# A change to a kernel

A Trainium2 kernel in raw Bass. Each change is traced through the code before it is run; then its result is given, and at the end why.

## The inputs

From the reference program:

~~~python
D_MODEL = 1024
BATCH = 1
SEQ = 256
DEPTH = 2
GRID_W = 64
CTX_LEN = 256
HEAD_DIM = 64
ATTN_WIDTH = D_MODEL // 2
N_Q_HEADS = ATTN_WIDTH // HEAD_DIM
N_KV_HEADS = N_Q_HEADS // 4
GQA_GROUP = N_Q_HEADS // N_KV_HEADS
KV_WIDTH = N_KV_HEADS * HEAD_DIM
POOL_WINDOWS = (2, 4, 8, 16)
N_POOL_GROUPS = len(POOL_WINDOWS)
POOL_WIDTH = D_MODEL // 4
POOL_GROUP = POOL_WIDTH // N_POOL_GROUPS
N_FOURIER_GROUPS = 4
FOURIER_WIDTH = D_MODEL // 4
FOURIER_GROUP = FOURIER_WIDTH // N_FOURIER_GROUPS
MIX_WIDTH = ATTN_WIDTH + POOL_WIDTH + FOURIER_WIDTH
Q_END = ATTN_WIDTH
K_END = Q_END + KV_WIDTH
KV_END = K_END + KV_WIDTH
POOL_END = KV_END + POOL_WIDTH
IN_WIDTH = POOL_END + FOURIER_WIDTH
D_FF = -(-8 * D_MODEL // (3 * 256)) * 256
Q_BLOCK = 128
ROPE_THETA = 10000.0
EPS = 1e-6
CONV_WIDTH = 512
CONV_K = 31
N_HEADS = 8
QK_DIM = 64
V_DIM = 2 * QK_DIM
ATTN_WIDTH_2 = N_HEADS * V_DIM
QK_COLS = N_HEADS * 2 * QK_DIM
D_FF_2 = 4 * D_MODEL
ROPE_BASE = 10000.0
CONV_OFF = 0
def setup_inputs(seed=0):
    out = dict(first_inputs(seed))
    for name, value in second_inputs(seed + 1).items():
        if name != "x":
            out[name + "_2"] = value
    return out
def setup_inputs(seed=0):
    import zlib
    import numpy as np
    out = dict(_drawn_inputs(seed))
    spreads = {}
    factors = {'b_ada': 2.813,
     'g_mix': 5.12,
     'g_ffn': 3.017,
     'q_gain': 8.0,
     'k_gain': 8.0,
     'pool_scale': 7.207,
     'norm1_g_2': 8.0,
     'b_gate_2': 64.0,
     'q_norm_g_2': 28.929,
     'k_norm_g_2': 25.067,
     'lam_q_2': 3.752,
     'lam_k_2': 3.771,
     'attn_norm_g_2': 64.0,
     'b_dw_2': 64.0,
     'conv_ln_g_2': 64.0,
     'conv_ln_b_2': 64.0,
     'norm2_g_2': 6.733}
    for name, (base, spread) in spreads.items():
        noise = np.random.default_rng([zlib.crc32(name.encode()), seed]).standard_normal(out[name].shape)
        drawn = base * np.exp(spread * noise) if base else spread * noise
        out[name] = __import__('jax').numpy.asarray(drawn.astype(out[name].dtype))
    for name, factor in factors.items():
        out[name] = (out[name] * factor).astype(out[name].dtype)
    return out
~~~

## The kernel

This version passes the check below. Parts that the changes do not touch are left out, as marked.

~~~python
from contextlib import ExitStack
import numpy as np
import concourse.bass as bass
from concourse import mybir
P = 128
F32 = mybir.dt.float32
F32R = mybir.dt.float32r
ALU = mybir.AluOpType
ACT = mybir.ActivationFunctionType
AX_X = mybir.AxisListType.X
D = 1024
KD = D // P
NX = 256
NT = 512
HD = 64
FF1 = 2816
FF2 = 4096
CONV_K = 31
PAD = CONV_K // 2
EPS = 1e-6
GRID_W = 64
WINDOWS = (2, 4, 8, 16)
PPAD = 8
RAW = 4
HL = 4
AHEAD = 3
UNIT = 1024
ADA_BANKS = 3
LAYERS = 4
LAM_INIT = [0.8 - 0.6 * float(np.exp(-0.3 * i)) for i in range(2)]
class Step:
    by_k = False
    def __init__(self, kind=None, i=None, number=None, layer=None, src=None, k0=None, nk=None, n=None, role=None, m=None,
                 gain=None, func=None, dst=None, dst_free=None, other=None, free=None, gate=None, wk0=None, tile=None,
                 k=None, ready=None, mat=None, q=None, slot=None, slot_free=None, norm_done=None, block=None, item=None,
                 bank=None, half=None, which=None, stream=None, what=None, idx=None, h=None, j=None, glu=None, ev=None,
                 first=None, qslot=None, kslot=None, vslot=None, c0=None, keys=None, steps=None, units=None,
                 blocks=None, place=None, total=None, psum=None, sq=None, r=None, made=None,
                 ox=None):
        self.kind, self.i, self.number, self.layer, self.src, self.k0 = kind, i, number, layer, src, k0
        self.nk, self.n, self.role, self.m, self.gain, self.func = nk, n, role, m, gain, func
        self.dst, self.dst_free, self.other, self.free, self.gate, self.wk0 = dst, dst_free, other, free, gate, wk0
        self.tile, self.k, self.ready, self.mat, self.q, self.slot = tile, k, ready, mat, q, slot
        self.slot_free, self.norm_done, self.block, self.item, self.bank, self.half = slot_free, norm_done, block, item, bank, half
        self.which, self.stream, self.what, self.idx, self.h, self.j = which, stream, what, idx, h, j
        self.glu, self.ev, self.first, self.qslot, self.kslot, self.vslot = glu, ev, first, qslot, kslot, vslot
        self.c0, self.keys, self.steps, self.units, self.blocks, self.place = c0, keys, steps, units, blocks, place
        self.total, self.psum, self.sq, self.r, self.made, self.ox = total, psum, sq, r, made, ox
VEC = {}
def _columns():
    at = 0
    for layer in range(LAYERS):
        first = layer < 2
        names = [("b_ada", 48), ("g1", 8), ("g2", 8), ("qg", 1), ("kg", 1)]
        names += [("pscale", 2)] if first else [("b_gate", 16), ("og", 1), ("b_dw", 4), ("ln_g", 4), ("ln_b", 4), ("w_dw", 4 * CONV_K)]
        for name, n in names:
            VEC[layer, name] = (at, at + n)
            at += n
    return at
NVEC = _columns()
def hidden_groups(layer):
    n = (FF1 if layer < 2 else FF2) // P
    return [list(range(a, min(a + 8, n))) for a in range(0, n, 8)]
def plan():
    steps, raw, blocks = [], [], []
    c = {}
    counts = {}
    last = {}
    used = {}
    def signal(name, n=1):
        c[name] = c.get(name, 0) + n
        return name, c[name]
    def take(resource, slots, release):
        n = used.get(resource, 0)
        used[resource] = n + 1
        slot = n % slots
        before = last.get((resource, slot))
        last[resource, slot] = release
        return slot, before
    def use_aux(s):
        s.aux_value = signal("aux_read")[1]
        s.aux_free = ("aux_read", s.aux_value - 1)
        s.rd = after("aux_read")
    def step(kind, **kw):
        s = Step(kind=kind, i=counts.get(kind, 0), **kw)
        counts[kind] = s.i + 1
        steps.append(s)
        return s
    def after(name):
        return name, c.get(name, 0)
    def wb(layer, mat, m, src, k0, nk, n, role, **kw):
        w = len(blocks)
        s = step("wb", number=w, layer=layer, src=src, k0=k0, nk=nk, n=n, role=role, m=m, **kw)
        blocks.append((mat, m, kw.get("wk0", 0), nk))
        s.src_ready = after("act_ready" if src == "act" else "mix_ready")
        release = {"q": "out_act", "v": "out_act", "pool": "out_act", "sg": "out_act", "sig": "out_act"}.get(role, "out_dve")
        rel = signal(release)
        s.out, s.out_free = take("out", 2, rel)
        s.rel = rel
        return s
    def finish_mix(s, n=1):
        s.mix = signal("mix_ready", n)
    def qk_block(layer, mat, m, n, gain):
        s = wb(layer, mat, m, "act", 0, KD, n, "q", gain=gain)
        s.sq_free = last.get(("sq", 0))
        s.qg, s.qg_free = take("qg", 2, None)
        return s
    def rstd(k, n, ready, mat="ones", sq="sq", q=None):
        s = step("rstd", k=k, n=n, ready=ready, mat=mat, sq=sq, q=q)
        use_aux(s)
        s.y_free = last.get(("y", 0))
        s.ms_free = after("rstd_done")
        if q:
            s.block = q.layer // 2
            s.exp_free = last.get(("exp", 0))
            s.turned = signal("turn_ready")
            signal("turn_read")
        return s
    def newton(r):
        s = step("newton", r=r, n=r.n)
        r.done = signal("rstd_done")
        last[r.sq, 0] = r.done
        return r
    def qk_norm(q):
        return rstd(HD, q.n, q.rel, "heads", q=q)
    def qk_finish(r, dst, slot, dst_free):
        q = r.q
        step("turn", q=q, block=q.layer // 2)
        newton(r)
        s = step("rope", q=q, n=q.n, dst=dst, slot=slot, dst_free=dst_free, norm_done=r.done, block=q.layer // 2)
        s.done = signal("qk_ready")
        last["qg", q.qg] = s.done
        last["y", 0] = s.done
        return s
    def scores(item):
        item.sc = signal("score_exp")
        _, item.sc_free = take("sc", 1, item.sc)
        last["exp", 0] = item.sc
        item.turn_free = after("turn_read")
        item.e, item.e_free = take("e", 2, None)
        item.s_done = signal("scores_done")
        last["qT", item.qslot] = item.s_done
        step("S", item=item)
    def normalize(item):
        item.p_ready = signal("p_ready")
        step("N", item=item)
    def turn_probs(item):
        s = step("T", item=item)
        s.pt = []
        for h in range(2 if item.first else 1):
            ev = signal("pt_read")
            pt, free = take("pt", 2 if item.first else 1, ev)
            pts, pts_free = take("pts", 2, None)
            s.pt.append(Step(bank=pt, free=free, ev=ev, slot=pts, slot_free=pts_free))
        last["e", item.e] = s.pt[-1].ev
        item.pt = s.pt
    def values(item):
        s = step("PV", item=item)
        item.pv_done = signal("pv_done")
        for p in item.pt:
            last["pts", p.slot] = item.pv_done
        s.pv_free = last.get(("pv", 0))
    def outputs(item):
        s = step("O", item=item)
        if item.first:
            s.hi = signal("lin_hi")
        else:
            s.o_free = last.get(("o", item.oslot))
        last["pv", 0] = signal("mix_ready") if item.first else signal("o_ready")
        item.o_done = last["pv", 0]
    def attend(items, fills):
        nonlocal before
        n = 2 * len(items)
        for j, item in enumerate(items):
            part = lambda k: [g for a in fills[k * len(fills) // n:(k + 1) * len(fills) // n] for g in [a()]]
            if before:
                turn_probs(before)
            scores(item)
            part(2 * j)
            normalize(item)
            if before:
                values(before)
            part(2 * j + 1)
            if before:
                outputs(before)
            before = item
    before = None
    def attend_last():
        nonlocal before
        turn_probs(before)
        values(before)
        outputs(before)
        before = None
    def transpose(src, made, v_slot, v_free):
        s = step("tt", src=src, n=made.n, ready=made.rel, slot=v_slot, slot_free=v_free)
        s.ev = signal("pt_read")
        s.pt, s.pt_free = take("pt", 2 if made.layer < 2 else 1, s.ev)
        last[src, 0] = s.ev
        return s
    def ada(layer, bank, half, k, psum="sc"):
        s = step("ada", layer=layer, bank=bank, half=half, k=k, psum=psum)
        s.used = signal("ada_used")
        raw.append(("ada", s))
        if (half, k) == (0, 0):
            s.sc_free = last.get(("sc", 0)) if psum == "sc" else last.get(("pt", 1))
        if (half, k) == (1, KD - 1):
            s.mods = signal("mods_read")
            last[("sc", 0) if psum == "sc" else ("pt", 1)] = s.mods
            signal("mods_ready")
        return s
    def ada_list(layer, banks=range(ADA_BANKS)):
        return [(layer, b, h, k) for b in banks for h in range(2) for k in range(KD)]
    def norm_square(m, n, ready):
        s = step("nacc", m=m, n=n, ready=ready)
        s.sq_done = signal("square_done")
        if m:
            s.acc = signal("square_added")
            s.qg, s.qg_free = take("qg", 2, s.acc)
        else:
            s.sq_free = last.get(("sq", 0))
        return s
# ... lines 222 to 234 left out
    def resid(layer, mat, m, k0, nk, n, gate, squares=False, **kw):
        s = wb(layer, mat, m, "mix", k0, nk, n, "resid", gate=gate, **kw)
        s.mods = ("mods_ready", layer * ADA_BANKS + (2 if gate == 16 else 3))
        return s
    def spread(main, fill):
        n = len(main)
        done = 0
        for j, f in enumerate(main):
            f()
            upto = (j + 1) * len(fill) // n
            for g in fill[done:upto]:
                g()
            done = upto
    def ffn(layer, n, fill, next_n):
        first = layer < 2
        todo = []
        groups = hidden_groups(layer)
        state = {}
        def up(g, j, tile, half):
            def go():
                if first:
                    if half == 0:
                        s = wb(layer, "w_gate", tile, "act", 0, KD, n, "sg", func=ACT.Silu)
                        s.qg, s.qg_free = take("sgl", 2, None)
                        state["sg"] = s
                        return
                    s = wb(layer, "w_up", tile, "act", 0, KD, n, "hid")
                    s.other = state["sg"]
                    last["sgl", s.other.qg] = s.rel
                else:
                    s = wb(layer, "w_mlp1", tile, "act", 0, KD, n, "sqr")
                    s.relu = signal("relu_done")
                    s.sg, s.sg_free = take("sgl", 2, s.rel)
                s.hf, s.hf_free = take("hf", 2, None)
                s.j = j
                s.mix_free = ("wb_done", state["down_end"]) if "down_end" in state else None
                s.mix_free = s.mix_free or ("wb_done", state.get("w_out_end", 0))
                s.hi = signal("hid_hi")
                finish_mix(s)
                last["hf", s.hf] = s.mix
            return go
        def down(g, m):
            def go():
                k0 = groups[g][0]
                s = resid(layer, "w_down", m, 0, len(groups[g]), n, 40, wk0=k0)
                s.by_k = True
                if m == KD - 1:
                    state["down_end"] = len(blocks)
                if g == len(groups) - 1 and next_n:
                    norm_square(m, next_n, s.rel)
            return go
        state["w_out_end"] = len(blocks)
        for g, tiles in enumerate(groups):
            for j, t in enumerate(tiles):
                todo.append(up(g, j, t, 0))
                if first:
                    todo.append(up(g, j, t, 1))
            todo += [down(g, m) for m in range(KD)]
        spread(todo, [lambda a=a: ada(*a) for a in fill])
    def q_items(first, qslot, kslot, vslot, tile, context, ready):
        out = []
        for stream in range(2 if context else 1):
            for qt in range(2):
                c0 = stream * NX + qt * P
                keys = (NX, NT) if stream else (0, NT)
                out.append(Step(first=first, qslot=qslot, kslot=kslot, vslot=vslot, tile=tile, c0=c0,
                                           keys=keys, ready=ready))
        return out
    def layer_first(layer, ada_head=()):
        both = layer == 0
# ... lines 305 to 309 left out
        held = {}
        def block(name, *args):
            def go():
                held[name] = qk_block(layer, *args) if name[0] in "kq" else w(*args[:-1], **args[-1])
            return go
        def turn_norm(name):
            def go():
                held[name, "r"] = qk_norm(held[name])
            return go
        def finish(name, dst, slot):
            def go():
                held[name, "done"] = qk_finish(held[name, "r"], dst, slot, last.get((dst, slot))).done
            return go
        four = [None, None]
        def four_block(i):
            def go():
                four[i] = w("w_fr", i, n, "v", dst="ff", dst_free=last.get(("ff", 0)))
            return go
        def four_transpose(i):
            def go():
                four[i].t = transpose("ff", four[i], ("ft", 0), last.get(("ft", 0)))
            return go
        def four_tokens(i, stream):
            def go():
                s = step("dft", stream=stream, ready=four[i].t.ev, free=last.get(("uc", 0)) if stream == 0 else None)
                use_aux(s)
                last["ft", 0] = s.rd
                four[i].u = s.rd
            return go
        def four_channels(i):
            def go():
                s = step("dfc", n=n, ready=four[i].u, free=last.get(("fd", 0)))
                use_aux(s)
                last["uc", 0] = s.rd
                four[i].f = s.rd
            return go
        made = {}
        def mix_linear(kind, i):
            def go():
                s = step("lin", what=kind, idx=i, n=n, ready=four[i].f if kind == "w_four" else made["windows"].done)
                s.layer = layer
                use_aux(s)
                s.hf, s.hf_free = take("lf", 1, None)
                s.hi = signal("lin_hi")
                s.tile = (4 if kind == "w_pool" else 6) + i
                if kind == "w_pool":
                    last["pd", 0] = s.rd
                else:
                    last["fd", 0] = s.rd
                made[kind, i] = s
            return go
        def mix_low(kind, i):
            def go():
                s = step("linlo", made=made[kind, i])
                finish_mix(s)
                last["lf", 0] = s.mix
            return go
        def pool_block(i):
            def go():
                made["pool", i] = w("w_pl", i, n, "pool", dst_free=last.get(("pu", 0)))
            return go
        def windows():
            pw = step("windows", n=n, ready=made["pool", 1].rel, free=last.get(("pd", 0)))
            pw.done = signal("windows_done")
            last["pu", 0] = pw.done
            made["windows"] = pw
        def v_turn():
            held["vt"] = transpose("vf", held["v"], ("v", 0), last.get(("v", 0))).ev
        head = [block("k", "w_k", 0, NT, "kg"),
                block("v", "w_v", 0, NT, "v", dict(dst="vf", dst_free=last.get(("vf", 0)))),
                turn_norm("k"), pool_block(0), v_turn, finish("k", "kT", 0), pool_block(1),
                block("q0", "w_q", 0, n, "qg"), windows, four_block(0), turn_norm("q0"), four_transpose(0), finish("q0", "qT", 0)]
        spread(head, ada_head)
        streams = range(2 if both else 1)
        work = [four_tokens(0, st) for st in streams] + [four_channels(0), mix_linear("w_four", 0), four_block(1),
                mix_low("w_four", 0), four_transpose(1)] + [four_tokens(1, st) for st in streams]
        work += [four_channels(1), mix_linear("w_four", 1), mix_linear("w_pool", 0)]
        work = work[:-1] + [mix_low("w_four", 1)] + work[-1:] + [mix_low("w_pool", 0), mix_linear("w_pool", 1), mix_low("w_pool", 1)]
        per = -(-len(work) // 4)
# ... lines 389 to 403 left out
    def layer_second(layer, ada_head=()):
        both = layer == 2
        n = NT if both else NX
        norm(layer, 1, NT)
        w = lambda mat, m, n, role, **kw: wb(layer, mat, m, "act", 0, KD, n, role, **kw)
        glu = []
        for t in range(4):
            g = w("w_cg", t, n, "sg", func=ACT.Sigmoid)
            g.qg, g.qg_free = take("sgl", 2, None)
            a = w("w_ca", t, n, "glu", other=g, free=last.get(("cz", 0)))
            last["sgl", g.qg] = a.rel
            glu.append(a)
        taps = [(t,) for t in range(CONV_K)]
        state = {"tap": 0}
        def conv_tap():
            if state["tap"] < CONV_K:
                s = step("tap", j=state["tap"], n=n, layer=layer, glu=glu[-1].rel)
                s.done = signal("tap_done", 4)
                state["tap"] += 1
        def conv_norm():
            s = step("lnm", n=n, layer=layer)
            s.sq_free = last.get(("sq", 0))
            s.sum = signal("ln_sum")
            s.taps = after("tap_done")
            use_aux(s)
            s.sqs = signal("ln_sq", 4)
            s.vs = signal("ln_sum")
            s.qg_free = [last.get(("qg", 0)), last.get(("qg", 1))]
            r = newton(rstd(512, n, s.vs))
            s = step("lnx", n=n, layer=layer, norm_done=r.done)
            s.x0 = c.get("ln_x", 0)
            signal("ln_x", 4)
            s.h0 = c.get("ln_h", 0)
            signal("ln_h", 4)
            finish_mix(s, 4)
            last["y", 0] = s.mix
            last["qg", 0] = last["qg", 1] = s.mix
        def gated(mat, gate_tile, m, k0, nk, role):
            g = w("w_gt", gate_tile, n, "sig", tile=gate_tile)
            g.qg, g.qg_free = take("qg", 2, None)
            y = wb(layer, mat, m, "mix", k0, nk, n, role, other=g)
            if role == "yattn":
                y.done = signal("s_done")
            last["qg", g.qg] = y.rel
        held = {}
        def head_work(h):
            def k_block():
                held["k", h] = qk_block(layer, "w_k", h, NT, "kg")
            def v_block():
                held["v", h] = w("w_v", h, NT, "v", dst="vf", dst_free=last.get(("vf", 0)))
            def q_block():
                held["q", h] = qk_block(layer, "w_q", h, n, "qg")
            def k_norm():
                held["k", h] = qk_norm(held["k", h])
            def q_norm():
                held["q", h] = qk_norm(held["q", h])
            def k_done():
                held["kr", h] = qk_finish(held["k", h], "kT", h % 2, last.get(("kT", h % 2)))
            def v_turn():
                held["vt", h] = transpose("vf", held["v", h], ("v", h % 2), last.get(("v", h % 2)))
            def q_done():
                held["qr", h] = qk_finish(held["q", h], "qT", h % 2, last.get(("qT", h % 2)))
            return [k_block, v_block, k_norm, v_turn, k_done, q_block, q_norm, q_done]
        def out_norm(h):
            def square():
                s = step("osq", n=n, slot=h % 2)
                s.ready = held["o", h]
                s.sq_free = last.get(("sqo", 0))
                s.done = signal("o_squared")
                held["os", h] = s.done
            def total():
                held["or", h] = rstd(P, n, held["os", h], sq="sqo")
            def scale():
                r = newton(held["or", h])
                s = step("ox", n=n, h=h, norm_done=r.done, layer=layer, slot=h % 2)
                s.x = signal("ox_ready")
                s.hi = signal("ox_hi")
                last["y", 0] = s.x
                s.mix_free = None if h < 4 else ("wb_done", state["yconv_end"])
                held["ox", h] = s
            def low():
                s = step("oxlo", ox=held["ox", h])
                finish_mix(s)
                last["o", h % 2] = s.mix
            return [square, total, scale, low]
        def tapped(fills):
            return [g for f in fills for g in (f, conv_tap)]
        ada_left = [lambda a=a: ada(*a, psum="pt") for a in ada_head]
        for f in head_work(0):
            f()
            conv_tap()
        for h in range(8):
            if h == 4:
                while state["tap"] < CONV_K:
                    conv_tap()
                conv_norm()
                for m in range(KD):
                    gated("w_conv_out", m, m, 4, 4, "yconv")
                state["yconv_end"] = len(blocks)
            its = q_items(False, h % 2, h % 2, h % 2, h, both, (held["kr", h].done, held["qr", h].done, held["vt", h].ev))
            for it in its:
                it.layer = layer
                it.oslot = h % 2
            def mark(h=h):
                held["o", h - 1] = after("o_ready")
            nxt = head_work(h + 1) if h < 7 else [lambda: None] * 8
            k_block, v_block, k_norm, v_turn, k_done, q_block, q_norm, q_done = nxt
            old = out_norm(h - 1) if h else [lambda: None] * 4
            fills = [[k_block], [v_block, k_norm, k_done]]
            late = [[old[0], q_block], [old[1], v_turn, old[2]], [q_norm], [old[3]], [q_done], []]
            if len(its) == 2:
                late = [[old[0], q_block, old[1], v_turn], [old[2], q_norm, old[3], q_done]]
            groups = fills + late
            ada_now = ada_left[:48 // 3] if h < 3 else []
            ada_left = ada_left[len(ada_now):]
            for j, g in enumerate(groups):
                g.append(conv_tap)
                a, b = j * len(ada_now) // len(groups), (j + 1) * len(ada_now) // len(groups)
                g += ada_now[a:b]
                if g[0] not in (k_block,):
                    g.append(conv_tap)
                if j == 2 and h:
                    g.insert(0, mark)
            attend(its, [lambda g=g: [f() for f in g] for g in groups])
            last["kT", h % 2] = after("scores_done")
            last["v", h % 2] = ("pv_done", c.get("pv_done", 0) + 1)
        attend_last()
        held["o", 7] = after("o_ready")
        for f in out_norm(7):
# ... lines 533 to 565 left out
    def split_upto(n):
        nonlocal w_at
        while w_at < min(n, len(blocks)):
            stream.append(("w", w_at))
            w_at += 1
# ... lines 571 to 592 left out
    return Step(steps=steps, units=units, blocks=blocks, place=place, total=c)
PLAN = plan()
def build(nc, xin, ctx2, vec, cvec, lamv, wsmall, const, stream, out):
    plan_ = PLAN
    steps, blocks, place = plan_.steps, plan_.blocks, plan_.place
    raw_entries = [e for e in plan_.units if e[0] != "ctx2"]
    with ExitStack() as ctx:
        def sb(name, shape, dt=F32):
            return ctx.enter_context(nc.sbuf_tensor(name, shape, dt))
        def bank(name):
            return ctx.enter_context(nc.psum_tensor(name, [P, 512], F32))
# ... lines 604 to 609 left out
        w_hi = sb("w_hi", [P, HL, UNIT], F32R)
        w_lo = sb("w_lo", [P, HL, UNIT], F32R)
# ... lines 612 to 627 left out
        sq = sb("sq", [P, NT])
# ... lines 629 to 637 left out
        outb = [bank("out0"), bank("out1")]
# ... lines 639 to 643 left out
        def part(n):
            at[0] += n
            return consts[:, at[0] - n:at[0]]
        ident, ones, heads = part(P), part(P), part(P)
# ... lines 648 to 667 left out
        sq_o = spare[:, 0:NT]
        o_rows = [o_t[:, :], spare[:, NT:2 * NT]]
        ada_turn = stage[:, 4336:4848]
        turned = scb[1][:, 0:NX]
        def col(layer, name, j=0, n=1):
            a = VEC[layer, name][0] + j
            return vecs[:, a:a + n]
# ... lines 675 to 679 left out
        S = {n: ctx.enter_context(nc.semaphore(n)) for n in names}
        landed = [ctx.enter_context(nc.semaphore(f"landed{j}")) for j in range(RAW)]
        block = ctx.enter_context(nc.Block())
        def wait(eng, what):
            if what is not None and what[1] > 0:
                eng.wait_ge(S[what[0]], what[1])
        def wait_landed(eng, r):
            eng.wait_ge(landed[r % RAW], 16 * (r // RAW + 1))
        def halves(n):
            return range(n // NX)
        last_block = len(blocks)
        @block.sync
        def _(sp):
# ... lines 693 to 697 left out
            for kind, what in plan_.units:
# ... lines 699 to 706 left out
                if r >= RAW:
                    before = raw_entries[r - RAW]
                    if before[0] == "w":
                        sp.wait_ge(S["lo_ready"], before[1] + 1)
                    else:
                        sp.wait_ge(S["ada_used"], before[1].used[1])
# ... lines 713 to 717 left out
            for s in steps[-KD:]:
                wait(sp, s.rel)
                sp.dma_start(out[s.m * P:(s.m + 1) * P, :], x[:, s.m, 0:NX]).then_inc(S["stored"], 16)
            sp.wait_ge(S["stored"], 16 * KD)
        @block.tensor
        def _(pe):
            seen = {"act": 0, "mix": 0}
            def need(src, name, value):
                if value > seen[src]:
                    seen[src] = value
                    pe.wait_ge(S[name], value)
            for s in steps:
                if s.kind == "lam":
                    pe.wait_ge(S["const_in"], 16)
                    pe.wait_ge(S["lam_ready"], 1)
                    nc.tensor.matmul(pvb[:, 0:4], ones[0:HD, :], lam_prod[:, :], start=True, stop=True).then_inc(S["lam_ready"], 1)
                elif s.kind == "ada":
                    if (s.half, s.k) == (0, 0):
# ... lines 736 to 740 left out
                    ada_bank = scb[0] if s.psum == "sc" else ptb[1]
                    u = raw[:, s.r % RAW, :].rearrange("p (m q j) -> p q m j", q=4, j=32)
                    for q in range(4):
                        ins = nc.tensor.matmul(ada_bank[32 * q:32 * q + 2, s.half * NX:(s.half + 1) * NX],
                                               cv[:, s.layer // 2, s.k, :], u[:, q], start=(s.k == 0), stop=(s.k == KD - 1))
                    ins.then_inc(S["ada_used"], 1)
                elif s.kind == "wb":
                    hi, lo = (act_hi, act_lo) if s.src == "act" else (mix_hi, mix_lo)
                    slot = s.number % HL
                    wait(pe, s.out_free)
                    pe.wait_ge(S["lo_ready"], s.number + 1)
                    ps = outb[s.out][:, 0:s.n]
                    name, ready = s.src_ready
                    in_order = s.src == "act" or s.by_k
                    for k in range(s.nk):
                        need(s.src, name, ready - s.nk + k + 1 if in_order else ready)
                        wl = w_lo[:, slot, k * P:(k + 1) * P]
                        wh = w_hi[:, slot, k * P:(k + 1) * P]
                        xh = hi[:, s.k0 + k, 0:s.n]
                        nc.tensor.matmul(ps, wl, xh, start=(k == 0), stop=False)
                        nc.tensor.matmul(ps, wh, lo[:, s.k0 + k, 0:s.n], start=False, stop=False)
                        ins = nc.tensor.matmul(ps, wh, xh, start=False, stop=(k == s.nk - 1))
                    ins.then_inc(S["wb_done"], 1)
                elif s.kind == "rstd":
                    wait(pe, s.ready)
                    wait(pe, s.aux_free)
                    m = heads if s.mat == "heads" else ones
                    squares = sq if s.sq == "sq" else sq_o
                    nc.tensor.matmul(aux[:, 0:s.n], m, squares[:, 0:s.n], start=True, stop=True).then_inc(S["aux_ready"], 1)
                    if s.q:
                        wait(pe, s.exp_free)
                        nc.tensor.matmul(turned, swap[s.block], qg[:, s.q.qg, 0:NX], start=True, stop=True)\
                            .then_inc(S["turn_ready"], 1)
                elif s.kind == "tt":
                    src = vf if s.src == "vf" else f_in
                    wait(pe, s.ready)
                    wait(pe, s.pt_free)
                    for t in range(s.n // P):
# ... lines 779 to 805 left out
                elif s.kind == "S":
# ... lines 807 to 809 left out
                    wait(pe, it.sc_free)
                    wait(pe, it.turn_free)
                    a, b = it.keys
                    for h in range(2):
# ... lines 814 to 839 left out
                elif s.kind == "lnm":
                    pe.wait_ge(S["ln_sum"], s.sum[1])
                    wait(pe, s.aux_free)
                    nc.tensor.matmul(aux[:, 0:s.n], ones, sq[:, 0:s.n], start=True, stop=True).then_inc(S["aux_ready"], 1)
        @block.scalar
        def _(act):
            chain = [0]
            tables = [None]
            def exp_tables():
                if tables[0] != "exp":
                    nc.scalar.preload_act_table_set("natural_log_exp_and_others")
                    tables[0] = "exp"
            def link(ins):
                chain[0] += 1
                ins.then_inc(S["act_seq"], 1)
                act.wait_ge(S["act_seq"], chain[0])
            def split_hi(number):
                if number >= last_block:
                    return
                wait_landed(act, place[number])
                if number >= HL:
                    act.wait_ge(S["wb_done"], number - HL + 1)
                n = blocks[number][3] * P
                nc.scalar.copy(w_hi[:, number % HL, 0:n], raw[:, place[number] % RAW, 0:n]).then_inc(S["hi_ready"], 1)
            act.wait_ge(S["vec_in"], 48)
            nc.scalar.activation(cv[:, :, :, :], cv[:, :, :, :], ACT.Silu).then_inc(S["silu_ready"], 1)
            for s in steps:
# ... lines 867 to 872 left out
                elif s.kind == "wb":
                    split_hi(s.number + AHEAD)
                    ps = outb[s.out][:, 0:s.n]
                    if s.role == "q":
                        wait(act, s.sq_free)
                        wait(act, s.qg_free)
                        act.wait_ge(S["wb_done"], s.number + 1)
                        nc.scalar.activation(sq[:, 0:s.n], ps, ACT.Square)
                        nc.scalar.activation(qg[:, s.qg, 0:s.n], ps, ACT.Copy, scale=col(s.layer, s.gain)).then_inc(S["out_act"], 1)
                    elif s.role == "v":
                        wait(act, s.dst_free)
                        act.wait_ge(S["wb_done"], s.number + 1)
                        dst = vf if s.dst == "vf" else f_in
                        nc.scalar.copy(dst[:, 0:s.n], ps).then_inc(S["out_act"], 1)
                    elif s.role == "pool":
                        wait(act, s.dst_free)
                        act.wait_ge(S["wb_done"], s.number + 1)
                        nc.scalar.copy(p_in[:, s.m, 0:s.n // NX, PPAD:PPAD + NX],
                                       ps.rearrange("p (s n) -> p s n", n=NX)).then_inc(S["out_act"], 1)
                    elif s.role == "sg":
                        wait(act, s.qg_free)
                        act.wait_ge(S["wb_done"], s.number + 1)
                        tables[0] = None
                        nc.scalar.activation(e_t[:, s.qg, 0:s.n], ps, s.func).then_inc(S["out_act"], 1)
                    elif s.role == "sig":
                        wait(act, s.qg_free)
                        act.wait_ge(S["wb_done"], s.number + 1)
                        tables[0] = None
                        nc.scalar.activation(qg[:, s.qg, 0:s.n], ps, ACT.Sigmoid, bias=col(s.layer, "b_gate", s.tile))\
                            .then_inc(S["out_act"], 1)
                    elif s.role == "hid":
                        act.wait_ge(S["out_dve"], s.rel[1])
                        wait(act, s.mix_free)
                        nc.scalar.copy(mix_hi[:, s.j, 0:s.n], e_t[:, 2 + s.hf, 0:s.n]).then_inc(S["hid_hi"], 1)
                    elif s.role == "sqr":
                        wait(act, s.sg_free)
                        act.wait_ge(S["wb_done"], s.number + 1)
                        nc.scalar.activation(e_t[:, s.sg, 0:s.n], ps, ACT.Relu).then_inc(S["relu_done"], 1)
                        act.wait_ge(S["out_dve"], s.rel[1])
                        wait(act, s.mix_free)
                        nc.scalar.copy(mix_hi[:, s.j, 0:s.n], e_t[:, 2 + s.hf, 0:s.n]).then_inc(S["hid_hi"], 1)
                elif s.kind == "nacc":
# ... lines 915 to 920 left out
                    if s.m:
                        wait(act, s.qg_free)
                        nc.scalar.activation(qg[:, s.qg, 0:s.n], x[:, s.m, 0:s.n], ACT.Square).then_inc(S["square_done"], 1)
                    else:
                        wait(act, s.sq_free)
                        nc.scalar.activation(sq[:, 0:s.n], x[:, s.m, 0:s.n], ACT.Square).then_inc(S["square_done"], 1)
                elif s.kind == "rstd":
                    act.wait_ge(S["aux_read"], s.aux_value)
# ... lines 929 to 932 left out
                    squares = sq if s.sq == "sq" else sq_o
                    nc.scalar.activation(squares[:, 0:s.n], rs[:, 0:s.n], ACT.Square).then_inc(S["guess_ready"], 1)
                elif s.kind == "nx":
                    wait(act, s.mods)
# ... lines 937 to 977 left out
                    it = s.item
                    act.wait_ge(S["pv_done"], it.pv_done[1])
                    nc.scalar.copy(mix_hi[:, it.tile, it.c0:it.c0 + P], pvb[:, 0:P]).then_inc(S["lin_hi"], 1)
                elif s.kind == "osq":
                    wait(act, s.ready)
                    wait(act, s.sq_free)
                    nc.scalar.activation(sq_o[:, 0:s.n], o_rows[s.slot][:, 0:s.n], ACT.Square).then_inc(S["o_squared"], 1)
                elif s.kind == "ox":
                    act.wait_ge(S["ox_ready"], s.x[1])
                    wait(act, s.mix_free)
                    nc.scalar.activation(mix_hi[:, s.h, 0:s.n], o_rows[s.slot][:, 0:s.n], ACT.Copy, scale=col(s.layer, "og")).then_inc(S["ox_hi"], 1)
                elif s.kind == "lnm":
                    act.wait_ge(S["aux_read"], s.aux_value)
                    for f in s.qg_free:
                        wait(act, f)
                    for t, dst in enumerate((sq, qg[:, 0, :], qg[:, 1, :], ms)):
                        nc.scalar.activation(dst[:, 0:s.n], z_sum[:, t, 0:s.n], ACT.Square).then_inc(S["ln_sq"], 1)
                elif s.kind == "lnx":
                    for t in range(4):
# ... lines 997 to 1009 left out
            def link(ins):
                chain[0] += 1
                ins.then_inc(S["pool_seq"], 1)
                pool.wait_ge(S["pool_seq"], chain[0])
# ... lines 1014 to 1042 left out
            def link(ins):
                chain[0] += 1
                ins.then_inc(S["dve_seq"], 1)
                dve.wait_ge(S["dve_seq"], chain[0])
            def split_lo(number):
                if number >= last_block:
                    return
                dve.wait_ge(S["hi_ready"], number + 1)
                n = blocks[number][3] * P
                nc.vector.tensor_tensor(w_lo[:, number % HL, 0:n], raw[:, place[number] % RAW, 0:n],
                                        w_hi[:, number % HL, 0:n].bitcast(F32), ALU.subtract).then_inc(S["lo_ready"], 1)
            def hidden_lo():
                if held:
                    s = held.pop()
                    dve.wait_ge(S["hid_hi"], s.hi[1])
                    nc.vector.tensor_tensor(mix_lo[:, s.j, 0:s.n], e_t[:, 2 + s.hf, 0:s.n],
                                            mix_hi[:, s.j, 0:s.n].bitcast(F32), ALU.subtract).then_inc(S["mix_ready"], 1)
# ... lines 1060 to 1152 left out
                        nc.vector.tensor_tensor(turn[:, :], rope_s[s.block], turned, ALU.mult).then_inc(S["turn_read"], 1)
# ... lines 1154 to 1160 left out
                    def xn(m):
                        nc.vector.tensor_tensor(e_t[:, m % 2, 0:s.n], x[:, m, 0:s.n], rs[:, 0:s.n], ALU.mult).then_inc(S["xn_ready"], 1)
                    def lo(m):
                        dve.wait_ge(S["xh_ready"], s.h0 + m + 1)
                        nc.vector.tensor_tensor(act_lo[:, m, 0:s.n], e_t[:, m % 2, 0:s.n], act_hi[:, m, 0:s.n].bitcast(F32),
                                                ALU.subtract).then_inc(S["act_ready"], 1)
# ... lines 1167 to 1282 left out
                    def zn(t):
                        nc.vector.tensor_tensor(qg[:, t % 2, 0:s.n], z_sum[:, t, 0:s.n], rs[:, 0:s.n], ALU.mult).then_inc(S["ln_x"], 1)
                    def zlo(t):
                        dve.wait_ge(S["ln_h"], s.h0 + t + 1)
                        nc.vector.tensor_tensor(mix_lo[:, 4 + t, 0:s.n], qg[:, t % 2, 0:s.n],
                                                mix_hi[:, 4 + t, 0:s.n].bitcast(F32), ALU.subtract).then_inc(S["mix_ready"], 1)
# ... lines 1289 to 1309 left out
        elif mat in ("w_k", "w_v", "w_pl", "w_fr"):
# ... lines 1311 to 1324 left out
        if mat in at:
# ... lines 1326 to 1335 left out
    for kind, what in PLAN.units:
# ... lines 1337 to 1345 left out
def constants():
# ... lines 1347 to 1364 left out
    both = np.concatenate([np.cos(turn), np.sin(turn)], axis=1)
# ... lines 1366 to 1368 left out
    scale = 1 / np.sqrt(NX * HD)
    parts += [np.tile(np.cos(turn) * scale, (2, 1)), np.tile(-np.sin(turn) * scale, (2, 1))]
# ... lines 1371 to 1374 left out
    parts.append(np.repeat(counts, HD, axis=0).reshape(2, P, NX).transpose(1, 0, 2).reshape(P, -1))
    return np.ascontiguousarray(np.concatenate([a.astype(f) for a in parts], axis=1))
def pack_vectors(inputs):
    out = np.zeros((P, NVEC), np.float32)
    def put(layer, name, a):
        c0, c1 = VEC[layer, name]
        out[:, c0:c1] = a
    for layer in range(LAYERS):
        i = layer % 2
        tiles = lambda a: a.reshape(-1, P).T
        if layer < 2:
# ... lines 1386 to 1388 left out
            put(layer, "qg", np.tile(inputs["q_gain"][i], 2)[:, None])
            put(layer, "kg", np.tile(inputs["k_gain"][i], 2)[:, None])
            put(layer, "pscale", tiles(inputs["pool_scale"][i]))
        else:
# ... lines 1393 to 1395 left out
            put(layer, "qg", np.tile(inputs["q_norm_g_2"][i], 2)[:, None])
            put(layer, "kg", np.tile(inputs["k_norm_g_2"][i], 2)[:, None])
# ... lines 1398 to 1420 left out
def kernel(**inputs):
    import concourse.bacc as bacc
    from concourse.bass_utils import run_bass_kernel_spmd
    inputs = {k: np.asarray(v) for k, v in inputs.items()}
    arrays = layouts(inputs)
    nc = bacc.Bacc("TRN2", target_bir_lowering=False, num_devices=1)
    aps = [nc.dram_tensor(n, a.shape, mybir.dt.from_np(a.dtype), kind="ExternalInput").ap() for n, a in arrays.items()]
    out = nc.dram_tensor("out", (D, NX), F32, kind="ExternalOutput").ap()
    build(nc, *aps, out)
    r = run_bass_kernel_spmd(nc, [arrays], core_ids=[0])
    return np.ascontiguousarray(r.results[0]["out"].T)[None]
~~~

## The check

Each version is built for the chip and then run in the instruction-level simulator with its race detector on. The run must end, and the outputs must be finite and agree with the reference within bounds. A version can fail by a data race, a semaphore race, a deadlock, NaN or inf, wrong values, a read of memory that it has not written, or a refusal by the build. The simulator fills memory that was never written with NaN and refuses most reads of bytes that still belong to an earlier tile.

## Change 1, to the kernel above

~~~diff
--- before.py
+++ after.py
@@ -97,12 +97,15 @@
         rel = signal(release)
         s.out, s.out_free = take("out", 2, rel)
         s.rel = rel
+        s.mate = None
         return s
+    def together(a, b):
+        a.mate, b.mate = b, a
     def finish_mix(s, n=1):
         s.mix = signal("mix_ready", n)
-    def qk_block(layer, mat, m, n, gain):
-        s = wb(layer, mat, m, "act", 0, KD, n, "q", gain=gain)
-        s.sq_free = last.get(("sq", 0))
+    def qk_block(layer, mat, m, n, gain, sq="sq"):
+        s = wb(layer, mat, m, "act", 0, KD, n, "q", gain=gain, sq=sq)
+        s.sq_free = last.get((sq, 0))
         s.qg, s.qg_free = take("qg", 2, None)
         return s
     def rstd(k, n, ready, mat="ones", sq="sq", q=None):
@@ -122,7 +125,7 @@
         last[r.sq, 0] = r.done
         return r
     def qk_norm(q):
-        return rstd(HD, q.n, q.rel, "heads", q=q)
+        return rstd(HD, q.n, q.rel, "heads", sq=q.sq, q=q)
     def qk_finish(r, dst, slot, dst_free):
         q = r.q
         step("turn", q=q, block=q.layer // 2)
@@ -290,7 +293,11 @@
                 if first:
                     todo.append(up(g, j, t, 1))
             todo += [down(g, m) for m in range(KD)]
-        spread(todo, [lambda a=a: ada(*a) for a in fill])
+        todo[0]()
+        a = steps[-1]
+        todo[1]()
+        together(a, steps[-1])
+        spread(todo[2:], [lambda a=a: ada(*a) for a in fill])
     def q_items(first, qslot, kslot, vslot, tile, context, ready):
         out = []
         for stream in range(2 if context else 1):
@@ -379,7 +386,10 @@
                 block("v", "w_v", 0, NT, "v", dict(dst="vf", dst_free=last.get(("vf", 0)))),
                 turn_norm("k"), pool_block(0), v_turn, finish("k", "kT", 0), pool_block(1),
                 block("q0", "w_q", 0, n, "qg"), windows, four_block(0), turn_norm("q0"), four_transpose(0), finish("q0", "qT", 0)]
-        spread(head, ada_head)
+        head[0]()
+        head[1]()
+        together(held["k"], held["v"])
+        spread(head[2:], ada_head)
         streams = range(2 if both else 1)
         work = [four_tokens(0, st) for st in streams] + [four_channels(0), mix_linear("w_four", 0), four_block(1),
                 mix_low("w_four", 0), four_transpose(1)] + [four_tokens(1, st) for st in streams]
@@ -411,6 +421,8 @@
             g = w("w_cg", t, n, "sg", func=ACT.Sigmoid)
             g.qg, g.qg_free = take("sgl", 2, None)
             a = w("w_ca", t, n, "glu", other=g, free=last.get(("cz", 0)))
+            if t == 0:
+                together(g, a)
             last["sgl", g.qg] = a.rel
             glu.append(a)
         taps = [(t,) for t in range(CONV_K)]
@@ -448,7 +460,7 @@
         held = {}
         def head_work(h):
             def k_block():
-                held["k", h] = qk_block(layer, "w_k", h, NT, "kg")
+                held["k", h] = qk_block(layer, "w_k", h, NT, "kg", sq="sqo")
             def v_block():
                 held["v", h] = w("w_v", h, NT, "v", dst="vf", dst_free=last.get(("vf", 0)))
             def q_block():
@@ -463,16 +475,16 @@
                 held["vt", h] = transpose("vf", held["v", h], ("v", h % 2), last.get(("v", h % 2)))
             def q_done():
                 held["qr", h] = qk_finish(held["q", h], "qT", h % 2, last.get(("qT", h % 2)))
-            return [k_block, v_block, k_norm, v_turn, k_done, q_block, q_norm, q_done]
+            return [q_block, k_block, q_norm, q_done, v_block, k_norm, k_done, v_turn]
         def out_norm(h):
             def square():
                 s = step("osq", n=n, slot=h % 2)
                 s.ready = held["o", h]
-                s.sq_free = last.get(("sqo", 0))
+                s.sq_free = last.get(("sq", 0))
                 s.done = signal("o_squared")
                 held["os", h] = s.done
             def total():
-                held["or", h] = rstd(P, n, held["os", h], sq="sqo")
+                held["or", h] = rstd(P, n, held["os", h])
             def scale():
                 r = newton(held["or", h])
                 s = step("ox", n=n, h=h, norm_done=r.done, layer=layer, slot=h % 2)
@@ -486,8 +498,11 @@
                 finish_mix(s)
                 last["o", h % 2] = s.mix
             return [square, total, scale, low]
-        def tapped(fills):
-            return [g for f in fills for g in (f, conv_tap)]
+        def gated_conv(m):
+            def go():
+                gated("w_conv_out", m, m, 4, 4, "yconv")
+                state["yconv_end"] = len(blocks)
+            return go
         ada_left = [lambda a=a: ada(*a, psum="pt") for a in ada_head]
         for f in head_work(0):
             f()
@@ -497,33 +512,33 @@
                 while state["tap"] < CONV_K:
                     conv_tap()
                 conv_norm()
-                for m in range(KD):
-                    gated("w_conv_out", m, m, 4, 4, "yconv")
-                state["yconv_end"] = len(blocks)
             its = q_items(False, h % 2, h % 2, h % 2, h, both, (held["kr", h].done, held["qr", h].done, held["vt", h].ev))
             for it in its:
                 it.layer = layer
                 it.oslot = h % 2
             def mark(h=h):
                 held["o", h - 1] = after("o_ready")
-            nxt = head_work(h + 1) if h < 7 else [lambda: None] * 8
-            k_block, v_block, k_norm, v_turn, k_done, q_block, q_norm, q_done = nxt
-            old = out_norm(h - 1) if h else [lambda: None] * 4
-            fills = [[k_block], [v_block, k_norm, k_done]]
-            late = [[old[0], q_block], [old[1], v_turn, old[2]], [q_norm], [old[3]], [q_done], []]
-            if len(its) == 2:
-                late = [[old[0], q_block, old[1], v_turn], [old[2], q_norm, old[3], q_done]]
-            groups = fills + late
-            ada_now = ada_left[:48 // 3] if h < 3 else []
+            q_block, k_block, q_norm, q_done, v_block, k_norm, k_done, v_turn = head_work(h + 1) if h < 7 else [lambda: None] * 8
+            square, total, scale, low = out_norm(h - 1) if h else [lambda: None] * 4
+            mark = mark if h else lambda: None
+            if both:
+                groups = [[q_block], [], [mark, q_norm, k_block, q_done], [square], [k_norm, v_block, k_done],
+                          [total, v_turn], [scale], [low]]
+            else:
+                groups = [[q_block], [k_block, q_norm, q_done], [mark, k_norm, square, v_block, k_done],
+                          [total, v_turn, scale, low]]
+            if h == 4:
+                late = groups[-4:] if both else groups[-2:]
+                for m in range(KD):
+                    late[m * len(late) // KD].append(gated_conv(m))
+            ada_now = ada_left[:12]
             ada_left = ada_left[len(ada_now):]
             for j, g in enumerate(groups):
+                if not both:
+                    g.insert(len(g) // 2, conv_tap)
                 g.append(conv_tap)
                 a, b = j * len(ada_now) // len(groups), (j + 1) * len(ada_now) // len(groups)
                 g += ada_now[a:b]
-                if g[0] not in (k_block,):
-                    g.append(conv_tap)
-                if j == 2 and h:
-                    g.insert(0, mark)
             attend(its, [lambda g=g: [f() for f in g] for g in groups])
             last["kT", h % 2] = after("scores_done")
             last["v", h % 2] = ("pv_done", c.get("pv_done", 0) + 1)
@@ -744,23 +759,28 @@
                         ins = nc.tensor.matmul(ada_bank[32 * q:32 * q + 2, s.half * NX:(s.half + 1) * NX],
                                                cv[:, s.layer // 2, s.k, :], u[:, q], start=(s.k == 0), stop=(s.k == KD - 1))
                     ins.then_inc(S["ada_used"], 1)
-                elif s.kind == "wb":
+                elif s.kind == "wb" and (s.mate is None or s.number < s.mate.number):
                     hi, lo = (act_hi, act_lo) if s.src == "act" else (mix_hi, mix_lo)
-                    slot = s.number % HL
-                    wait(pe, s.out_free)
-                    pe.wait_ge(S["lo_ready"], s.number + 1)
-                    ps = outb[s.out][:, 0:s.n]
+                    group = [s] if s.mate is None else [s, s.mate]
+                    for g in group:
+                        wait(pe, g.out_free)
+                    pe.wait_ge(S["lo_ready"], group[-1].number + 1)
                     name, ready = s.src_ready
                     in_order = s.src == "act" or s.by_k
                     for k in range(s.nk):
                         need(s.src, name, ready - s.nk + k + 1 if in_order else ready)
-                        wl = w_lo[:, slot, k * P:(k + 1) * P]
-                        wh = w_hi[:, slot, k * P:(k + 1) * P]
                         xh = hi[:, s.k0 + k, 0:s.n]
-                        nc.tensor.matmul(ps, wl, xh, start=(k == 0), stop=False)
-                        nc.tensor.matmul(ps, wh, lo[:, s.k0 + k, 0:s.n], start=False, stop=False)
-                        ins = nc.tensor.matmul(ps, wh, xh, start=False, stop=(k == s.nk - 1))
-                    ins.then_inc(S["wb_done"], 1)
+                        xl = lo[:, s.k0 + k, 0:s.n]
+                        for g in group:
+                            assert g.n <= s.n and g.nk == s.nk
+                            ps = outb[g.out][:, 0:g.n]
+                            wl = w_lo[:, g.number % HL, k * P:(k + 1) * P]
+                            wh = w_hi[:, g.number % HL, k * P:(k + 1) * P]
+                            nc.tensor.matmul(ps, wl, xh, start=(k == 0), stop=False)
+                            nc.tensor.matmul(ps, wh, xl, start=False, stop=False)
+                            ins = nc.tensor.matmul(ps, wh, xh, start=False, stop=(k == s.nk - 1))
+                            if k == s.nk - 1:
+                                ins.then_inc(S["wb_done"], 1)
                 elif s.kind == "rstd":
                     wait(pe, s.ready)
                     wait(pe, s.aux_free)
@@ -877,7 +897,7 @@
                         wait(act, s.sq_free)
                         wait(act, s.qg_free)
                         act.wait_ge(S["wb_done"], s.number + 1)
-                        nc.scalar.activation(sq[:, 0:s.n], ps, ACT.Square)
+                        nc.scalar.activation((sq if s.sq == "sq" else sq_o)[:, 0:s.n], ps, ACT.Square)
                         nc.scalar.activation(qg[:, s.qg, 0:s.n], ps, ACT.Copy, scale=col(s.layer, s.gain)).then_inc(S["out_act"], 1)
                     elif s.role == "v":
                         wait(act, s.dst_free)
@@ -981,7 +1001,7 @@
                 elif s.kind == "osq":
                     wait(act, s.ready)
                     wait(act, s.sq_free)
-                    nc.scalar.activation(sq_o[:, 0:s.n], o_rows[s.slot][:, 0:s.n], ACT.Square).then_inc(S["o_squared"], 1)
+                    nc.scalar.activation(sq[:, 0:s.n], o_rows[s.slot][:, 0:s.n], ACT.Square).then_inc(S["o_squared"], 1)
                 elif s.kind == "ox":
                     act.wait_ge(S["ox_ready"], s.x[1])
                     wait(act, s.mix_free)
~~~

### Trace

1. The diff, in order.
- `wb` sets `mate = None`; `together(a, b)` links two blocks.
- `qk_block`/`qk_norm` carry `sq`, choosing `sq` or `sq_o` (`spare[:, 0:NT]`).
- `ffn` pairs `todo[0]` with `todo[1]`; `layer_first` pairs k with v; `layer_second` pairs `w_cg`/`w_ca` at t=0. Touched: `outb`, `w_hi`, `w_lo`, `wb_done`, `lo_ready`.
- Heads reorder to q, k, v; k squares go to `sq_o`, `osq` squares to `sq`.
- `gated_conv` spreads eight gated blocks over the late groups of h=4; ada is 12 per head; taps move.
- PE runs a pair at its first member and skips the second. ACT picks the `q` square target; `osq` writes `sq`.

2. Is each pair adjacent, with the same source? k and v are `head[0]`, `head[1]`, and both take n=NT, nk=8. `w_cg` and `w_ca` have only `take` between them. In `ffn`, `up` traces one `wb` per call: sg/hid for first layers, sqr/sqr for tiles 0 and 1 otherwise. No `act_ready` is signalled between members, so `s.src_ready` of the first serves both. The assertion holds (n equal, nk=8).

3. Can PE starve at a pair (a, b=a+1)? It waits `lo_ready >= b+1`. ACT prepares `w_hi` of b at step b-3=a-2, waiting `wb_done >= b-3`, that is a-2: blocks up to a-3 done. PE reaches those before a. At step a ACT needs `wb_done >= a`, block a-1. At step b it needs `wb_done >= a+1`, which comes from a's k=7 matmul, not blocked by ACT step b. The DVE call site of `split_lo` and the stream construction are left out, so the depth there cannot be confirmed; the printed waits form no cycle.

4. Output banks: a and b alternate between slots 0 and 1. `b.out_free` is the release of a-1, a step before a. For a=0 both frees are None. Example, numbers 0 and 1: PE waits `lo_ready >= 2`, and for k=0..7 writes `out0` three times, then `out1` three times. At k=7 the increments are 1 and then 2. ACT's wait `number + 1` thus sees its own block complete. The PSUM page scopes `start` clearing to one bank × quadrant, so interleaved groups in two banks do not clear each other, and ACT reading bank a while PE writes bank b is no collision.

5. Weight slots: block b+4 overwrites b's `w_hi` only after `wb_done >= b+1`, and `split_lo` follows `hi_ready`. PE matmuls complete in program order per the TensorE page, so that count covers all reads of slot b%4.

6. Squares in `layer_second`. Could `osq` overwrite q's squares before their newton? For `both`, the parts run q_block (0), then q_norm, k_block, q_done (2), square (3), k_norm, v_block, k_done (4), total (5), scale (6). `last["sq", 0]` at square is q's `rstd_done`. The next q_block gets scale's where a scale precedes it, except in h=4, where the newton of `conv_norm` comes between. Without `both`: q_block (0); k_block, q_norm, q_done (1); k_norm, square, v_block, k_done (2); total, scale (3). There `square` writes `sq` while k's values sit in `sq_o`. PE and ACT select by `s.sq`. The DVE newton lines are left out; the plan frees by `last[r.sq, 0]`.

7. Are two rstd/newton pairs ever open together, sharing `rs`, `ms` and `aux`? Both orders in step 6 close each newton before the next rstd; head 0 runs q_norm, q_done, then k_norm, k_done. None overlap.

8. `take("qg", 2, None)` clears its release until a later step fills it. Would a gated block take a slot still held? In h=4, with `both`, m=0,1 land in group 4 after k_done, m=2,3 in 5, 4,5 in 6, 6,7 in 7. Otherwise 0..3 follow k_done in group 2 and 4..7 end group 3. Both q and k have released by then, and each gated block sets `last["qg", ...]` before the next take of its slot.

9. Gated data: `mix_hi[:, 4:8]` comes from `lnx` before the items of h=4. `src_ready` is the full current `mix_ready`, as `in_order` is false. The first `ox` writing tiles 4 and up is `out_norm(4)`, traced in h=5, with `yconv_end` then covering all eight. `out_norm(3)` in h=4 writes tile 3 only. The `yconv` destination lines are left out.

10. `turned` lies in `scb[1]`. S waits `turn_free`, so a `turn_read` it counts that was stranded behind a later N would hang. Each of q_norm/q_done and k_norm/k_done now shares one part, and `turn_read` is reached before the next S. PE's `exp_free` names an exp already issued by ACT.

11. `mark` needs `outputs(before)` of item 0, which follows part(1). `mark` is in part 2 in both layouts, and square follows it. `low` sets `last["o", (h-1)%2]` before head h+1's first output. v_turn waits on a `pv_done` produced in item 0; it sits in part 5 or part 3, later in program order.

12. Readiness: k's `qk_ready` value is now larger than q's. A reader waiting only for q would race; `ready` carries all three values, but the PE lines using it are left out. The printed tuple is complete.

13. Taps: 8 in head 0 plus 32 more by h=3 (8 groups, or 4×2 per head), at least 31. The `while` loop guards the rest. If `ada_head` has 48 entries it empties at h=3 (12×4); its bank `ptb[1]` is apart from T's slot 0, and three 16-step groups stay in order.

14. `lnm` overwrites `sq`, `qg` and `ms`. The newest newton before it is `scale`, on `sq`, so `sq_free` is the latest `rstd_done`; the `qg` frees are set. Does the earlier first use of `sq_o`, at head 0, meet another owner of `spare`? Its definition is left out, and no printed line uses it between glu and head 1.

15. Forecast: no fault appears in the printed lines. The riskiest new access is `osq` writing `sq` between k_norm and k_done, closed by `s.sq_free = last.get(("sq", 0))` with k in `sq_o`. Residual risk lies in the unseen aliasing of `spare` and in the left-out readiness waits. The version is expected to pass.

Verdict before the run: it passes the check (chance of passing: 82 in 100).

### Result

The version failed with a data race.

~~~text
PsumBankConflict: PSUM bank conflict (core 0): PE WRITE(sc1) and the earlier DVE READ(sc1) both use PSUM bank 3, partitions 0-31, and nothing orders them: the earlier instruction is DVE instruction #816 and engine PE is only synchronized with DVE instructions through #815.
Prior Instruction I-21834 : DVE TensorTensor wait:S[turn_ready]>=11 out=[dt.float32@turn_set:[[256, 128], [1, 256]]] in=[dt.float32@consts_set+1408:[[3328, 128], [1, 256]], dt.float32@sc1_set:[[512, 128], [1, 256]]] op=AluOpType.mult  update:S[turn_read]++1
Current Instruction I-7634 :  PE Matmult wait:S[score_exp]>=24 out=[dt.float32@sc1_set:[[512, 128], [1, 256]]] in=[dt.float32@qg_set:[[1024, 128], [1, 256]], dt.float32@consts_set+512:[[3328, 128], [1, 128]]] start_tensor_calc=True stop_tensor_calc=True tile_size=(128, 128) tile_position=(0, 0)  update:S[turn_ready]++1
~~~

## Trying a fix

DVE instruction #816, waiting for `turn_ready` 11, multiplies `rope_s` by `turned`, which is `scb[1]`; the unordered PE matmul then writes that bank. `score_exp` 24 is the item count of the two first-kind layers (16 and 8), and each of these makes five turns, so turn 11 is head 0's q in layer 2 and the writer is its k. At this write PE waits only for `exp_free`; only S waits for `turn_free`. The old `head_work` had `q_block` after `k_done`; its `lo_ready` wait likely ordered the read. The returned list now leaves only `v_block` between `q_done` and `k_norm`, and later heads share the slip. Each rstd with a turn must wait for all earlier `turn_read`; taking the count in `rstd` covers every head and keeps the new order.

~~~diff
--- before.py
+++ after.py
@@ -117,4 +117,5 @@
             s.block = q.layer // 2
             s.exp_free = last.get(("exp", 0))
+            s.turn_free = after("turn_read")
             s.turned = signal("turn_ready")
             signal("turn_read")
@@ -790,4 +791,5 @@
                     if s.q:
                         wait(pe, s.exp_free)
+                        wait(pe, s.turn_free)
                         nc.tensor.matmul(turned, swap[s.block], qg[:, s.q.qg, 0:NX], start=True, stop=True)\
                             .then_inc(S["turn_ready"], 1)
~~~

For turn 12 the count taken is 11, so PE starts the k matmul only after DVE's multiply has read `turned`. In the printed orders each turn step precedes the next rstd with a turn, so the wait closes no cycle there. It adds no space and no semaphore. What remains is a fault hidden behind this one: the left-out waits of S on `ready`, the owners of `spare`, or the spread gated blocks. Chance of passing: 80 in 100.

The patched version passed the check.

The run confirms that the wait for `turn_read` closes the reported conflict; the patched version was not run on a chip. It cures the fault. Two points of the cause need correcting. Its `lo_ready` order is a guess at left-out lines; the order that the printed lines show runs through `sq_free`. "later heads share the slip" is false: S separates their turns; layer 3's prologue shares it.

## Why change 1 failed

The deciding rule is in the Trainium skill's PSUM page: two engines on one bank and quadrant must be ordered. By that page an overlap on a chip raises `PSUM_COLLISION`, and colliding reads mostly return wrong data; this version was not run on a chip.

The passing kernel was protected through `sq`. In the prologue, q's block was traced after `k_done`, so by `sq_free` ACT waited for k's `rstd_done` before it squared q and raised `out_act`. That `rstd_done` comes from `newton`, traced after `turn`. The lines that run `newton` are left out, so this last link, that it runs on DVE behind the read of `turned`, is inferred. PE waits for `out_act` as `s.ready`.

Tracing `k_block` ahead of `q_norm` and moving k's squares to `sqo` cut that chain. The patch names the missing order directly.

The trace in hindsight. Step 10 fell short. It tested `turned` only for a hang and for S overwriting it ("S waits `turn_free`"). It never asked what orders one rstd's turned matmul after the previous DVE read.

Step 7 compounded this. "Both orders in step 6 close each newton before the next rstd" is the order of the plan, which does not hold PE back from DVE.

Step 6 followed the split of `sq` and `sq_o` for overwritten squares only. It did not list what the shared `sq_free` had also ordered.

Step 15's "no fault appears in the printed lines" was false, because the unguarded write of `turned` is printed. It also named `osq` writing `sq` as the riskiest access and put the residual risk only in left-out lines.

The printed PE branch shows the gap: after `wait(pe, s.exp_free)` comes the matmul into `turned`. Tracing k_norm's waits in `head_work(0)` leads to k's `out_act`, whose `sq_free` is now the last `sqo` release. The printed lines set none before layer 2's head 0, and in layer 3 it is an older one, so nothing there waits for q's `rstd_done`. Inside the heads, `scores(item)` lies between q_norm and k_norm and S waits `turn_free`; the prologue has no S. Steps 4 and 5 on pairing hold.

To carry over. When a change moves a user of a scratch buffer to another buffer, or traces it earlier, list every access that the old release wait ordered indirectly, and check that another wait still orders each of them at every place where it is traced, a prologue included.
